# A change to a kernel

A Trainium2 kernel in Tile. Each change is traced through the code before it is run; then its result is given, and at the end why.

## The inputs

From the reference program:

~~~python
D_MODEL = 1024
BATCH = 1
SEQ = 1024
DEPTH = 1
DEC_BATCH = 1
DEC_SEQ = 64
PAST_LEN = 128
CHUNK = 64
Q_BLOCK = 128
A_HEADS = 4
A_HEAD_DIM = 128
A_WIDTH = A_HEADS * A_HEAD_DIM
B_HEADS = 4
B_HEAD_DIM = 64
B_WIDTH = B_HEADS * B_HEAD_DIM
C_GROUPS = 4
C_GROUP_DIM = 64
C_WIDTH = C_GROUPS * C_GROUP_DIM
POOL_WINDOWS = (2, 4, 8, 16)
POOL_STATE = 15
D_MIX = A_WIDTH + B_WIDTH + C_WIDTH
SPLIT_SIZES = (A_WIDTH, A_WIDTH, A_WIDTH, A_WIDTH, B_WIDTH, B_WIDTH, B_WIDTH, B_WIDTH, C_WIDTH, C_WIDTH)
D_IN = 4 * A_WIDTH + 4 * B_WIDTH + 2 * C_WIDTH
N_MEM = 256
X_HEADS = 4
X_HEAD_DIM = D_MODEL // X_HEADS
EPS = 1e-6
kernel_name = 'hybrid_stream_encoder_step'
F32 = jnp.float32
_drawn_inputs = setup_inputs
def setup_inputs(seed: int = 0) -> dict:
    key = jax.random.key(seed)
    ks = jax.random.split(key, 24)
    def nrm(k, shape, scale=1.0):
        return jax.random.normal(k, shape, F32) * scale
    def gain(k, shape, s=0.05):
        return 1.0 + s * jax.random.normal(k, shape, F32)
    return {
        'x_prompt': nrm(ks[0], (BATCH, SEQ, D_MODEL)),
        'x_sample': nrm(ks[1], (DEC_BATCH, DEC_SEQ, D_MODEL)),
        'mem_prompt': nrm(ks[2], (BATCH, N_MEM, D_MODEL)),
        'cache_sb_k': nrm(ks[3], (DEPTH, DEC_BATCH, PAST_LEN, B_HEADS, B_HEAD_DIM)),
        'cache_sb_v': nrm(ks[4], (DEPTH, DEC_BATCH, PAST_LEN, B_HEADS, B_HEAD_DIM)),
        'state_hgrn': nrm(ks[5], (DEPTH, DEC_BATCH, A_HEADS, A_HEAD_DIM, A_HEAD_DIM), 0.3),
        'state_pool': nrm(ks[6], (DEPTH, DEC_BATCH, POOL_STATE, C_WIDTH)),
        'cache_mem_k': nrm(ks[7], (DEPTH, DEC_BATCH, N_MEM, X_HEADS, X_HEAD_DIM)),
        'cache_mem_v': nrm(ks[8], (DEPTH, DEC_BATCH, N_MEM, X_HEADS, X_HEAD_DIM)),
        'norm_mix_pre': gain(ks[9], (DEPTH, D_MODEL)),
        'norm_mix_post': gain(ks[10], (DEPTH, D_MODEL)),
        'w_in': nrm(ks[11], (DEPTH, D_MODEL, D_IN), D_MODEL ** -0.5),
        'hgrn_lb_logits': nrm(ks[12], (DEPTH, A_WIDTH), 0.5),
        'hgrn_onorm_g': gain(ks[13], (DEPTH, A_WIDTH)),
        'w_pool': nrm(ks[14], (DEPTH, C_GROUPS, C_GROUP_DIM, C_GROUP_DIM), C_GROUP_DIM ** -0.5),
        'pool_scale': gain(ks[15], (DEPTH, C_WIDTH), 0.1),
        'w_out': nrm(ks[16], (DEPTH, D_MIX, D_MODEL), D_MIX ** -0.5),
        'norm_x_pre': gain(ks[17], (DEPTH, D_MODEL)),
        'norm_x_post': gain(ks[18], (DEPTH, D_MODEL)),
        'norm_mem': gain(ks[19], (DEPTH, D_MODEL)),
        'w_xq': nrm(ks[20], (DEPTH, D_MODEL, D_MODEL), D_MODEL ** -0.5),
        'w_xk': nrm(ks[21], (DEPTH, D_MODEL, D_MODEL), D_MODEL ** -0.5),
        'w_xv': nrm(ks[22], (DEPTH, D_MODEL, D_MODEL), D_MODEL ** -0.5),
        'w_xo': nrm(ks[23], (DEPTH, D_MODEL, D_MODEL), D_MODEL ** -0.5),
    }
def setup_inputs(seed=0):
    import zlib
    import numpy as np
    out = dict(_drawn_inputs(seed))
    spreads = {}
    factors = {'cache_sb_k': 3.301, 'state_hgrn': 7.858}
    for name, (base, spread) in spreads.items():
        noise = np.random.default_rng([zlib.crc32(name.encode()), seed]).standard_normal(out[name].shape)
        drawn = base * np.exp(spread * noise) if base else spread * noise
        out[name] = __import__('jax').numpy.asarray(drawn.astype(out[name].dtype))
    for name, factor in factors.items():
        out[name] = (out[name] * factor).astype(out[name].dtype)
    return out
~~~

## The kernel

This version passes the check below. Parts that the changes do not touch are left out, as marked.

~~~python
from contextlib import ExitStack
import concourse.bass as bass
import concourse.tile as tile
from concourse import mybir
from concourse.masks import make_identity
from concourse._compat import with_exitstack
F32 = mybir.dt.float32
F32R = mybir.dt.float32r
BF16 = mybir.dt.bfloat16
AF = mybir.ActivationFunctionType
ALU = mybir.AluOpType
AX = mybir.AxisListType
P = 128
D = 1024
KT = D // P
SEQ = 1024
SMP = 64
T = SEQ + SMP
NT = 9
NMEM = 256
EPS = 1e-6
QSCALE = 128 ** -0.5
NEG = -1e30
# ... lines 24 to 29 stand in the diff
COL = dict(aq=0, af=512, ai=1024, ag=1536, bq=2048, bk=2304, bv=2560, bg=2816, cu=3072, cg=3328)
def _rows(i):
    return P if i < 8 else SMP
class Sched:
    class Task:
        def __init__(self, gen, name):
            self.gen, self.name, self.dep, self.wait = gen, name, {}, None
    def __init__(self):
        self.t = dict(PE=0.0, ACT=0.0, DVE=0.0, POOL=0.0)
        self.tasks, self.cur, self.done = [], None, {}
    def op(self, eng, cost):
        d = self.cur.dep if self.cur is not None else {}
        start = max([self.t[eng]] + [v for e, v in d.items() if e != eng])
        self.t[eng] = start + cost
        d[eng] = start + cost + LAT
        return d[eng]
    def fresh(self, **dep):
        self.cur.dep = dict(dep)
    def spawn(self, gen, name):
        t = Sched.Task(gen, name)
        t.dep = dict(self.cur.dep) if self.cur is not None else {}
        self.tasks.insert(len(self.tasks) - 1 if self.tasks else 0, t)
    def ready(self, t):
        if t.wait is not None:
            if t.wait not in self.done:
                return None
            return max([self.done[t.wait]] + [v for e, v in t.dep.items() if e != "PE"])
        return max([0.0] + [v for e, v in t.dep.items() if e != "PE"])
    def run(self, main):
        self.tasks.append(Sched.Task(main, "main"))
        while self.tasks:
# ... lines 61 to 70 left out
            assert best is not None, [(t.name, t.wait) for t in self.tasks]
            if best.wait is not None:
                best.dep["EV"] = self.done[best.wait]
                best.wait = None
            self.cur = best
            try:
                best.wait = next(best.gen)
            except StopIteration:
                self.done[best.name] = max([0.0] + list(best.dep.values()))
                self.tasks.remove(best)
            self.cur = None
@with_exitstack
# ... lines 83 to 89 stand in the diff
    s_sb_k, s_sb_v, s_hgrn, s_pool,
):
    nc = tc.nc
    PE, ACT, DVE, POOL, SP = nc.tensor, nc.scalar, nc.vector, nc.gpsimd, nc.sync
    xp, xs = x_prompt[0], x_sample[0]
    def xrows(i):
        return xp[i * P:(i + 1) * P, :] if i < 8 else xs[:, :]
    def yrows(i):
        return y_prompt[0, i * P:(i + 1) * P, :] if i < 8 else y_sample[0]
    class TP:
        def __init__(self, name, side):
            self.cm = tc.tile_pool(name=name, bufs=1, side=side, reuse_waits="tile")
            self.p = self.cm.__enter__()
        def __call__(self, shape, dt, tag, bufs=1):
            return self.p.tile(shape, dt, tag=tag, name=tag, bufs=bufs)
        def close(self):
            self.cm.__exit__(None, None, None)
    const = TP("const", "left")
    keep = TP("keep", "left")
    wpool = TP("wpool", "right")
    ps = ctx.enter_context(tc.tile_pool(name="ps", bufs=1, space=bass.MemoryType.PSUM))
    dram = ctx.enter_context(tc.tile_pool(name="scratch", bufs=1, space=bass.MemoryType.DRAM))
    x1d = dram.tile([T, D], F32, name="x1d")
# ... lines 113 to 118 stand in the diff
        return ps.tile([P, 512], F32, tag="tp", name="tp", bufs=2)
    def ps_hg():
        return ps.tile([P, 512], F32, tag="hg", name="hg", bufs=3)
    def free(ap):
        n = 1
        for d in ap.shape[1:]:
            n *= d
        return n
    def mm(out, lhsT, rhs, start, stop, cost=None):
        n, m = free(rhs), free(lhsT)
        if cost is None:
            if lhsT.dtype == F32:
                cost = 0.04 if m <= 32 and n <= 32 else max(0.125 if m <= 64 else 0.22, n / 600.0)
            else:
                cost = max(0.113 if m > 64 else 0.06, n / 2400.0 + 0.005)
        sch.op("PE", cost)
        PE.matmul(out, lhsT=lhsT, rhs=rhs, start=start, stop=stop, skip_group_check=True)
    def tr(out, in_, n):
# ... lines 137 to 143 stand in the diff
        DVE.tensor_tensor(out=out, in0=a, in1=b, op=op)
    def stt(out, a, s, b, op0, op1):
        sch.op("DVE", 0.07 + free(out) / 960.0)
        DVE.scalar_tensor_tensor(out=out, in0=a, scalar=s, in1=b, op0=op0, op1=op1)
    def tsc(out, a, s, op):
        sch.op("DVE", 0.07 + free(out) / 1920.0)
        DVE.tensor_scalar(out=out, in0=a, scalar1=s, scalar2=None, op0=op)
    def copy(out, a):
        sch.op("DVE", 0.07 + free(out) / 960.0)
        DVE.tensor_copy(out, a)
    def sub(out, a, b):
        tt(out, a, b, ALU.subtract)
    def urgent():
# ... lines 157 to 168 stand in the diff
        SP.dma_start(t, src[0:1, :].broadcast_to([P, D]))
        return t
    def wload(src):
        raw = wpool([P, KT, P], F32, "wraw", 2)
        SP.dma_start(raw, src)
        return raw
    def split(src, hi, lo):
        act(hi, src, AF.Copy)
        sub(lo, src, hi.bitcast(F32))
    wready = {}
    def wblock(src):
        save, sch.cur = sch.cur, Sched.Task(None, "w")
        with urgent():
            raw = wload(src)
# ... lines 183 to 185 left out
        dep, sch.cur = sch.cur.dep, save
        return hi, lo, dict(dep)
    def small():
        return const([P, 8], F32, "small", 8)
    def rstd_of(ssq, n, inv, w=1):
        r = small()
        sch.op("POOL", 0.6)
        POOL.tensor_scalar(out=r[:n, :w], in0=ssq, scalar1=inv, scalar2=EPS, op0=ALU.mult, op1=ALU.add)
        POOL.tensor_tensor(out=r[:n, :w], in0=r[:n, :w], in1=mhalf[:n, :w], op=ALU.pow)
        return r
    def norm_rows(src, n, gain, hn):
        ssq = small()
        act(hn[:n], src, AF.Square, accum_out=ssq[:n, 0:1])
        r = rstd_of(ssq[:n, 0:1], n, 1.0 / D)
        stt(hn[:n], src, r[:n, 0:1], gain[:n], ALU.mult, ALU.mult)
    def transpose_split(hn, n, half, dhi, dlo, c0):
        pt = ps_tp().rearrange("p (k t) -> p k t", t=P)
        for k in range(4):
            kk = half * 4 + k
            tr(pt[:, k, :n], hn[:n, kk * P:(kk + 1) * P], n)
        ks = slice(half * 4, half * 4 + 4)
        split(pt[:, :, :n], dhi[:, ks, c0:c0 + n], dlo[:, ks, c0:c0 + n])
    def mm3(out, ops, every=0):
        n, cnt = len(ops), 0
        for i, (ahi, alo, bhi, blo) in enumerate(ops):
            mm(out, ahi, bhi, i == 0, False)
            mm(out, ahi, blo, False, False)
            mm(out, alo, bhi, False, i == n - 1)
            cnt += 3
            if every and cnt >= every and i < n - 1:
                cnt = 0
                yield None
    def run(gen):
        for _ in gen:
            pass
    def c_parts(t0, n):
        full = n // P
        out = [(t0 // P, 0, full, P)]
# ... lines 224 to 253 stand in the diff
        reset, fmask, blkmask, onorm = hgc
        groups = [(0, 512, P, 0), (512, 512, P, 4), (SEQ, SMP, SMP, 8)]
        S0 = hp([P, P], F32, "S0", 1)
        SP.dma_start(S0, state_hgrn[0, 0, h])
        ctxs = {}
        def prep(gi):
            t0, width, csz, v0 = groups[gi]
            nch = width // csz
            lf, lk, qq = logf[:, t0:t0 + width], lnk[:, t0:t0 + width], q[:, t0:t0 + width]
            def g(tag, bufs=1):
                return hp([P, 512], F32, tag, bufs)[:, :width]
            G = g("G", 2)
            sch.op("DVE", 0.07 + width / 480.0)
            DVE.tensor_tensor_scan(G, reset[:, :width], lf, 0.0, ALU.mult, ALU.add)
            M = g("M")
# ... lines 269 to 271 left out
            for b in LEVELS:
# ... lines 273 to 276 left out
                ev, gv, mv, qv = [x.rearrange("p (n two b) -> p n two b", two=2, b=b) for x in (e, G, M, qq)]
# ... lines 278 to 294 left out
            Qh = g("Qh")
# ... lines 296 to 298 left out
        def pe1(gi):
            t0, width, csz, v0 = groups[gi]
            nch, nq = width // csz, csz // 32
            x = ctxs[gi]
            E, k, qf, qq = x["E"], x["k"], x["qf"], x["qq"]
            AT = hp([P, 4, P], F32, "AT", 1)
            for c0 in range(0, nch, 2):
# ... lines 306 to 318 left out
                dg = hp([P, 2, 32], F32, "dg", 2)
# ... lines 320 to 326 left out
            for c in range(nch):
# ... lines 328 to 330 left out
                for s in range(0, csz, 64):
                    mm(pA[s:s + 32, c, s + 32:s + 64], E[32][:, o + s:o + s + 32], E[32][:, o + s + 32:o + s + 64],
                       True, True)
            if csz == P:
                act(AT[0:64, :nch, 64:128], pA[0:64, :nch, 64:128], AF.Copy)
            for s in range(0, csz, 64):
                act(AT[s:s + 32, :nch, s + 32:s + 64], pA[s:s + 32, :nch, s + 32:s + 64], AF.Copy)
            pk = ps_tp()
            for c in range(nch):
                tr(pk[:csz, c * P:(c + 1) * P], x["Kh"][:, c * csz:(c + 1) * csz], P)
# ... lines 341 to 366 stand in the diff
                act(o_sb[:csz, c, :], pO[:csz, c, :], AF.Square, accum_out=ssq[:csz, c:c + 1])
            r = rstd_of(ssq[:csz, :nch], csz, 1.0 / P, nch)
# ... lines 369 to 375 stand in the diff
            o_sb = ctxs[gi]["o"]
            pT = ps_tp().rearrange("p (c t) -> p c t", t=P)
            for c in range(nch):
                tr(pT[:, c, :csz], o_sb[:csz, c, :], csz)
            i0 = t0 // P
            cs = C[:, i0:i0 + nch, h, :csz]
            stt(cs, pT[:, :nch, :csz], onorm[:, h:h + 1], cs, ALU.mult, ALU.mult)
        prep(0)
        yield None
# ... lines 385 to 404 stand in the diff
        units = []
        for pair in range(2):
            for i in range(NT):
# ... lines 408 to 411 left out
                for pi, (s0, s1) in enumerate(ps_):
                    units.append(dict(pair=pair, i=i, base=base, s0=s0, n=s1 - s0, first=pi == 0,
                                      last=pi == len(ps_) - 1, prev=[None, None]))
# ... lines 415 to 461 left out
        def values(u):
            (qh, ql), (kh, kl), vb, cv = ops[u["pair"]]
            i, n, nq = u["i"], u["n"], _rows(u["i"])
            npc = (n + P - 1) // P
            po = ps_hg() if u["first"] else u["before"]["po"]
            u["po"] = po
            for c in range(npc):
                for e in range(2):
                    own = slice(64 * e, 64 * e + 64)
                    first, last = u["first"] and c == 0, u["last"] and c == npc - 1
                    if i < 8:
                        mm(po[own, :nq], vb[:, u["s0"] // P + c, own], u["wT"][e][:, c, :], first, last, 0.147)
                    elif c == 0:
                        mm(po[own, :nq], cv[:, own], u["wT"][e][:, 0, :nq], first, last, 0.1)
                    else:
                        mm(po[own, :nq], vb[:SMP, 8, own], u["wT"][e][:SMP, 1, :nq], first, last, 0.1)
            if u["last"]:
                cs = C[:, i, 4 + u["pair"], :nq]
                tt(cs, po[:, :nq], cs, ALU.mult)
                sch.done[("sb", u["pair"], i)] = sch.t["DVE"] + LAT
        nu = len(units)
        for k in range(nu + 2):
            if k < nu:
                if units[k]["pair"] == 1 and units[k - 1]["pair"] == 0:
                    yield "bv1"
                ready = dict(sch.cur.dep)
                scores(units[k])
            if 0 <= k - 2 < nu:
                values(units[k - 2])
# ... lines 491 to 497 stand in the diff
        hhi, hlo = hT[c]
        yield from mm3(o[:, :n], [(wb[0][:, k], wb[1][:, k], hhi[:, k, :n], hlo[:, k, :n]) for k in range(KT)], every)
        cur["o"] = o
    def gate_out(o, k, t0, n):
        for (i0, off, cnt, w) in c_parts(t0, n):
            act(C[:, i0:i0 + cnt, k, :w], o[:, off:off + cnt * w].rearrange("p (i t) -> p i t", t=w), AF.Silu)
    def token_major(src, dst):
        for i0 in range(0, NT, 4):
            pt = ps_tp().rearrange("p (c t) -> p c t", t=P)
            cn = min(NT, i0 + 4) - i0
            n = _rows(i0)
            for i in range(i0, i0 + cn):
                tr(pt[:n, i - i0, :], src[:, i * P:i * P + n], P)
            act(dst[:n, i0:i0 + cn, :], pt[:n, :cn, :], AF.Copy)
# ... lines 512 to 550 stand in the diff
        POOL.memset(negmask, 0.0)
        POOL.affine_select(out=negmask, in_=negmask, pattern=[[-1, P]], compare_op=ALU.is_gt,
                           fill=NEG, base=0, channel_multiplier=1)
        cur["masks"] = (identb, negmask)
        reset = const([P, 512], F32, "reset")
        POOL.memset(reset, 1.0)
        POOL.memset(reset.rearrange("p (c t) -> p c t", t=P)[:, :, 0:1], 0.0)
        blkmask = const([P, 4], F32, "blkmask")
        POOL.memset(blkmask, 0.0)
        for i in range(4):
            POOL.memset(blkmask[32 * i:32 * i + 32, i:i + 1], 1.0)
        fmask = const([P, 6, 32], F32, "fmask")
# ... lines 563 to 571 left out
        POOL.affine_select(out=fmask[0:32, 5, :], in_=fmask[0:32, 5, :], pattern=[[-1, 32]],
                           compare_op=ALU.not_equal, fill=QSCALE, base=0, channel_multiplier=1)
# ... lines 574 to 577 left out
        for ct in range(2):
            POOL.iota(invcnt[:, ct, :], pattern=[[1, 16]], base=1, channel_multiplier=0,
                      allow_small_or_imprecise_dtypes=True)
            for g in range(2):
                w = float(2 << (2 * ct + g))
                rs = slice(64 * g, 64 * g + 64)
                POOL.memset(invw[rs, ct:ct + 1], 1.0 / w)
                POOL.tensor_scalar(out=invcnt[rs, ct, :], in0=invcnt[rs, ct, :], scalar1=w, scalar2=None, op0=ALU.min)
        DVE.reciprocal(invcnt, invcnt)
        onorm = const([P, 4], F32, "onorm")
        SP.dma_start(onorm, hgrn_onorm_g)
        pscale = const([P, 2], F32, "pscale")
        SP.dma_start(pscale, pool_scale)
        wpl = const([P, 2, P], F32, "wpl")
        POOL.memset(wpl, 0.0)
# ... lines 593 to 613 stand in the diff
                    SP.dma_start(p_mem_k[rs, :], raw)
                    SP.dma_start(mkd[rs, :], raw)
                else:
                    def mv_out(raw, rs):
                        yield None
# ... lines 619 to 634 stand in the diff
                    yield f"hgrn{j - 2}"
                L = pool([P, T], F32, "L", 2)
                fl = pool([P, T], F32, "fl", 2)
            elif kind == "aq":
                q = pool([P, T], F32, "q", 2)
            elif kind == "ai":
                if j >= 1:
                    yield f"v{j - 1}"
                vT = pool([P, T], F32, "vT", 1)
                V = pool([P, NT, P], F32, "V", 1)
            elif kind == "cu":
# ... lines 646 to 651 stand in the diff
                SP.dma_start(u[:, so - 15:so], state_pool[j * P:(j + 1) * P, :])
            elif kind == "bq":
                qh = pool([P, T], F32R, "qh", 2)
                ql = pool([P, T], F32R, "ql", 2)
            elif kind == "bk":
                kh = pool([P, KEYS], F32R, "kh", 2)
                kl = pool([P, KEYS], F32R, "kl", 2)
                ck = pool([P, P], F32, "ck", 1)
                SP.dma_start(ck, cache_sb_k[j * P:(j + 1) * P, :])
                split(ck, kh[:, SEQ:SEQ + P], kl[:, SEQ:SEQ + P])
# ... lines 662 to 667 stand in the diff
                sch.fresh(**wb[2])
                yield from proj(wb, c, hT)
                o = cur["o"]
                n1 = min(n, SEQ - t0)
                with urgent():
                    if kind == "af":
                        act(L[:, t0:t0 + n], o[:, :n], AF.Abs)
                        copy(fl[:, t0:t0 + n], o[:, :n])
                    elif kind == "aq":
                        act(q[:, t0:t0 + n], o[:, :n], AF.Silu)
                    elif kind == "ai":
                        copy(vT[:, t0:t0 + n], o[:, :n])
                    elif kind == "ag":
                        gate_out(o, j, t0, n)
# ... lines 682 to 688 stand in the diff
                            copy(u[:, so:so + SMP], o[:, n1:n])
                    elif kind == "bq":
                        split(o[:, :n], qh[:, t0:t0 + n], ql[:, t0:t0 + n])
                    elif kind == "bk":
                        split(o[:, :n1], kh[:, t0:t0 + n1], kl[:, t0:t0 + n1])
                        if n1 < n:
                            split(o[:, n1:n], kh[:, SEQ + P:], kl[:, SEQ + P:])
                        act(kr[:, t0:t0 + n], o[:, :n], AF.Copy)
                    elif kind == "bv":
                        act(vr[:, t0:t0 + n], o[:, :n], AF.Copy)
            if kind == "af":
                act(L, L, AF.Exp, scale=-1.0)
                act(L, L, AF.Ln, bias=1.0)
                stt(L, fl, 0.0, L, ALU.min, ALU.subtract)
                sub(fl, L, fl)
                st["logf"], st["lnk"] = L, fl
            elif kind == "aq":
                st["q"] = q
            elif kind == "ai":
                def v_tm(vT, V, j):
                    yield None
                    if j >= 1:
                        yield f"hgrn{j - 1}"
# ... lines 712 to 719 stand in the diff
                s1 = pool([P, tot], F32, "s1", 1)
                s2 = pool([P, tot], F32, "s2", 1)
                lo = 1
                tt(s1[:, lo:], u[:, lo:], u[:, lo - 1:tot - 1], ALU.add)
# ... lines 724 to 726 left out
                for lev in range(nlev):
                    lo += shift
                    if lev == nlev - 1:
                        tt(b[64:P, lo:], a[64:P, lo:], a[64:P, lo - shift:tot - shift], ALU.add)
                        copy(b[0:64, lo:], a[0:64, lo:])
                    else:
                        tt(b[:, lo:], a[:, lo:], a[:, lo - shift:tot - shift], ALU.add)
                    a, b = b, a
                    shift *= 2
                stt(b[:, 0:SEQ], a[:, pad:pad + SEQ], invw[:, j:j + 1], u[:, pad:pad + SEQ], ALU.mult, ALU.subtract)
# ... lines 737 to 758 stand in the diff
                pool = TP("sb", "right")
            elif kind == "bq":
                st["bq"] = (qh, ql)
            elif kind == "bk":
                SP.dma_start(p_sb_k[j * P:(j + 1) * P, :], kr[:, 0:SEQ])
                SP.dma_start(s_sb_k[j * P:(j + 1) * P, :], kr[:, SEQ:T])
                st["bk"] = (kh, kl)
            elif kind == "bv":
                vb = pool([P, NT, P], F32, "vb", 2)
                cv = pool([P, P], F32, "cv", 2)
                SP.dma_start(cv, cache_sb_v[0, 0, :, 2 * j:2 * j + 2, :])
                def bv_tm(vr, vb, j, ops):
                    yield None
                    token_major(vr, vb)
                    cs = slice(j * P, (j + 1) * P)
# ... lines 774 to 783 left out
        big = TP("wout", "left")
        def load_wide(src, tiles, halves):
            save, sch.cur = sch.cur, Sched.Task(None, "w")
            for half in halves:
                hi, lo = tiles[half]
                for cb in range(4):
                    with urgent():
                        raw = wload(src[half * 4 + cb])
                        cs = slice(cb * P, (cb + 1) * P)
                        act(hi[:, :, cs], raw, AF.Copy)
                        sub(lo[:, :, cs], raw, hi[:, :, cs].bitcast(F32))
            dep, sch.cur = dict(sch.cur.dep), save
# ... lines 796 to 802 stand in the diff
                ahi = wpool([P, KT, P], F32R, "whi", 2)
                alo = wpool([P, KT, P], F32R, "wlo", 2)
                split(C[:, i, :, :n], ahi[:, :, :n], alo[:, :, :n])
            sch.cur.dep.update(wdep)
            yield None
            pp = []
            for half in range(2):
                p = ps_mm()
                yield from mm3(p[:n, :], [(ahi[:, k, :n], alo[:, k, :n], w[half][0][:, k, :], w[half][1][:, k, :])
# ... lines 812 to 814 left out
        def wide_norm(i, pp, gain, res, out):
            n = _rows(i)
            ssq = small()
            for half in range(2):
                cs = slice(half * 512, half * 512 + 512)
                act(out[:, cs], pp[half][:n, :], AF.Square, accum_out=ssq[:n, half:half + 1])
            sch.op("POOL", 0.2)
            POOL.tensor_tensor(out=ssq[:n, 2:3], in0=ssq[:n, 0:1], in1=ssq[:n, 1:2], op=ALU.add)
            r = rstd_of(ssq[:n, 2:3], n, 1.0 / D)
            for half in range(2):
                cs = slice(half * 512, half * 512 + 512)
                stt(out[:, cs], pp[half][:n, :], r[:n, 0:1], gain[:n, cs], ALU.mult, ALU.mult)
                tt(out[:, cs], out[:, cs], res[:, cs], ALU.add)
        for i in range(NT):
            n = _rows(i)
            sch.fresh()
            yield ("sb", 0, i)
            yield ("sb", 1, i)
            xt = wpool([P, D], F32, "wraw", 2)
            SP.dma_start(xt[:n], xrows(i))
            yield from wide(i, wo, wdep)
            with urgent():
# ... lines 837 to 862 stand in the diff
            mx = small()
            sch.op("DVE", 0.07 + 256 / 960.0)
            DVE.tensor_reduce(out=mx[:n, 0:1], in_=sc, axis=AX.X, op=ALU.max, negate=True)
            e = xq([P, NMEM], F32, "e", 4)
            act(e[:n], sc, AF.Exp, bias=mx[:n, 0:1], accum_out=mx[:n, 1:2])
            sch.op("DVE", 0.07)
            DVE.reciprocal(mx[:n, 2:3], mx[:n, 1:2])
            tsc(e[:n], e[:n], mx[:n, 2:3], ALU.mult)
            return e
        def cross(h, c, qhi, qlo, qs, kv):
            t0, n = CHUNKS[c]
# ... lines 874 to 901 left out
            i0 = t0 // P
            for dt in range(2):
                o = ps_hg()
                cs = slice(dt * P, dt * P + P)
# ... lines 906 to 916 left out
        for h in range(4):
            def load_kv(h):
                kr = xq([P, 2, NMEM], F32, "kraw", 1)
# ... lines 920 to 934 left out
            for c, (t0, n) in enumerate(CHUNKS):
# ... lines 936 to 952 left out
                if prev is not None:
                    save = dict(sch.cur.dep)
                    yield prev
                    sch.fresh(**save)
                sch.spawn(cross(h, c, qhi, qlo, qs, kv), f"cross{h}{c}")
                prev = f"cross{h}{c}"
        h2p.close()
        big = TP("wxo", "right")
        wx = [(big([P, KT, 512], F32R, f"wxhi{h}"), big([P, KT, 512], F32R, f"wxlo{h}")) for h in range(2)]
        wdep = load_wide(w_xo, wx, range(2))
        yield prev
# ... lines 964 to 978 stand in the diff
        sch.run(main())
# ... lines 980 to 986 stand in the diff
         ((256, 1024), 'float32'), ((1, 1, 1024, 4, 64), 'float32'),
         ((1, 1, 4, 128, 128), 'float32'), ((256, 15), 'float32'),
         ((1024, 256), 'float32'), ((1, 1, 256, 4, 256), 'float32'),
         ((256, 64), 'float32'), ((1, 1, 64, 4, 64), 'float32'),
# ... lines 991 to 997 stand in the diff
        a = a[0].reshape(k // P, P, n // P, P).transpose(2, 1, 0, 3)
    elif name == 'cache_sb_k':
        a = a[0, 0].reshape(P, 256).T
    elif name == 'state_pool':
        a = a[0, 0].T
    elif name == 'cache_mem_k':
        a = a[0, 0].transpose(1, 2, 0)
    return np.ascontiguousarray(a)
def lay_out(i, a):
# ... lines 1007 to 1009 left out
    elif i in (5, 11):
        a = a.T.reshape(1, 1, 15, 256)
    elif i == 6:
        a = a.T.reshape(1, 1, NMEM, 4, 256)
    return np.ascontiguousarray(a)
def kernel(**inputs):
    import numpy as _np
    import concourse.bacc as _bacc
    import concourse.tile as _tile
    from concourse import mybir as _mybir
    from concourse.bass_utils import run_bass_kernel_spmd as _run
# ... lines 1021 to 1031 stand in the diff
        dt = _mybir.dt.from_np(_np.dtype(dtype))
        args.append(nc.dram_tensor(f"out_{i}_dram", shape, dt, kind="ExternalOutput").ap())
    with _tile.TileContext(nc) as tc:
        hybrid_step(tc, *args)
    r = _run(nc, [arrays], core_ids=[0])
    return tuple(lay_out(i, r.results[0][f"out_{i}_dram"]) for i in range(len(_OUTS)))
~~~

## The check

Each version is built for the chip and then run in the instruction-level simulator with its race detector on. The run must end, and the outputs must be finite and agree with the reference within bounds. A version can fail by a data race, a semaphore race, a deadlock, NaN or inf, wrong values, a read of memory that it has not written, or a refusal by the build. The simulator fills memory that was never written with NaN and refuses most reads of bytes that still belong to an earlier tile. Tile gives a tile its slot at its first write; tiles of one tag take their slots in the order in which the code first writes them, while other ready work may be reordered; a deadlock over slots is found when the kernel is built. The race detector takes semaphore waits and drains, with what follows from them, as order. Queue order serves between TensorE's matmuls and transposes, except in the row-tile case below; on another engine it does not order a compute instruction's write after an earlier compute instruction's read, whatever the distance. It also counts as data races, when nothing orders them, two engines on one PSUM bank and 32-partition quadrant, reads included; two matmuls from different row tiles of one tiling mode into one bank and quadrant; and two Pool instructions in which different Q7 cores both read or both write the same 16 partitions, the cores being counted from each operand's start partition. A wait on an engine's compute instruction covers its earlier compute instructions. Most reads of SBUF or PSUM bytes last written under another tensor's name are refused, padding included.

## Change 1, to the kernel above

~~~diff
--- before.py
+++ after.py
@@ -24,6 +24,7 @@
 CHUNKS = ((0, 384), (384, 384), (768, 320))
 LAT = 0.25
 URGENT = 1500
+TABLE = {AF.Exp: 0, AF.Sigmoid: 2, AF.Ln: 5, AF.Silu: 18}
 LEVELS = (64, 32, 16, 8, 4, 2)
 FINE = (16, 8, 4, 2)
 KEYS = SEQ + P + SMP
@@ -83,7 +84,7 @@
 def hybrid_step(
     ctx: ExitStack,
     tc: tile.TileContext,
-    x_prompt, x_sample, xT, mem_prompt, cache_sb_k, cache_sb_v, state_hgrn, state_pool,
+    x_prompt, x_sample, mem_prompt, cache_sb_k, cache_sb_v, state_hgrn, state_pool,
     cache_mem_k, cache_mem_v, norm_mix_pre, norm_mix_post, w_in, hgrn_onorm_g,
     w_pool, pool_scale, w_out, norm_x_pre, norm_x_post, norm_mem, w_xq, w_xk, w_xv, w_xo,
     y_prompt, y_sample, p_sb_k, p_sb_v, p_hgrn, p_pool, p_mem_k, p_mem_v,
@@ -113,6 +114,7 @@
     mkd = dram.tile([D, NMEM], F32, name="mkd")
     mvd = dram.tile([NMEM, D], F32, name="mvd")
     sch = Sched()
+    cur = {}
     def ps_mm():
         return ps.tile([P, 512], F32, tag="mm", name="mm", bufs=3)
     def ps_tp():
@@ -137,7 +139,11 @@
         sch.op("PE", 0.11)
         PE.transpose(out, in_, ident[:n, :n])
     def act(out, in_, func, **kw):
-        sch.op("ACT", 0.2 + free(in_) / 1200.0)
+        t = TABLE.get(func)
+        sw = 1.3 if t is not None and t != cur.get("table") else 0.0
+        if t is not None:
+            cur["table"] = t
+        sch.op("ACT", 0.2 + sw + free(in_) / 1200.0)
         ACT.activation(out, in_, func, **kw)
     def tt(out, a, b, op):
         sch.op("DVE", 0.07 + free(out) / 960.0)
@@ -157,12 +163,8 @@
         return tc.high_priority(offset=URGENT)
     ident = const([P, P], F32, "ident")
     make_identity(nc, ident)
-    gcol = const([P, KT], F32, "gcol")
-    SP.dma_start(gcol, norm_mix_pre)
     mhalf = const([P, 4], F32, "mhalf")
     POOL.memset(mhalf, -0.5)
-    ones = const([P, P], F32, "ones")
-    POOL.memset(ones, 1.0)
     C = keep([P, NT, KT, P], F32, "C")
     def load_gain(pool, src, tag="gain", bufs=1):
         t = pool([P, D], F32, tag, bufs)
@@ -224,30 +226,15 @@
         if n % P:
             out.append((t0 // P + full, full * P, 1, n % P))
         return out
-    def prep_x(c, hhi, hlo, pool):
-        t0, n = CHUNKS[c]
-        xc = pool([P, KT, 384], F32, "xc", 1)
-        SP.dma_start(xc[:, :, :n], xT[:, :, t0:t0 + n])
-        dgs = []
-        nt = (n + P - 1) // P
-        for i in range(nt):
-            w = _rows(t0 // P + i)
-            xt = pool([P, D], F32, "xt", 3)
-            SP.dma_start(xt[:w], xrows(t0 // P + i))
-            ssq = small()
-            act(xt[:w], xt[:w], AF.Square, accum_out=ssq[:w, 0:1])
-            r = rstd_of(ssq[:w, 0:1], w, 1.0 / D)
-            dg = pool([P, P], F32, "dg", 3)
-            tsc(dg[:w, :w], ident[:w, :w], r[:w, 0:1], ALU.mult)
-            dgs.append((dg, w))
+    def prep_x(i, hT, g1, pool):
+        n = _rows(i)
+        xt = pool([P, D], F32, "xt", 3)
+        SP.dma_start(xt[:n], xrows(i))
+        hn = pool([P, D], F32, "hn", 2)
+        norm_rows(xt[:n], n, g1, hn)
         yield None
-        rb = ps_hg()
-        for i, (dg, w) in enumerate(dgs):
-            mm(rb[:, i * P:i * P + w], ones[:w, :], dg[:w, :w], True, True)
-        for k in range(KT):
-            stt(xc[:, k, :n], xc[:, k, :n], gcol[:, k:k + 1], rb[:, :n], ALU.mult, ALU.mult)
-        for k in range(0, KT, 4):
-            split(xc[:, k:k + 4, :n], hhi[:, k:k + 4, :n], hlo[:, k:k + 4, :n])
+        for half in range(2):
+            transpose_split(hn, n, half, hT[i // 3][0], hT[i // 3][1], (i % 3) * P)
     def hgrn(h, st, hp, hgc):
         yield f"v{h}"
         logf, lnk, q, V = st["logf"], st["lnk"], st["q"], st["V"]
@@ -341,26 +328,33 @@
             Kt = hp([P, 512], F32, "Kt")
             act(Kt[:csz, :nch * P], pk[:csz, :nch * P], AF.Copy)
             x["AT"], x["Kt"] = AT, Kt
-        def pe2(gi, S):
+        def pe2a(gi, S):
             t0, width, csz, v0 = groups[gi]
             nch = width // csz
             x = ctxs[gi]
-            AT, Kt, Qh = x["AT"], x["Kt"], x["Qh"]
             pS = ps_hg().rearrange("p (c t) -> p c t", t=P)
             for c in range(nch):
-                mm(pS[:, c, :], Kt[:csz, c * P:(c + 1) * P], V[:csz, v0 + c, :], True, True)
-            pO = ps_hg().rearrange("p (c t) -> p c t", t=P)
+                mm(pS[:, c, :], x["Kt"][:csz, c * P:(c + 1) * P], V[:csz, v0 + c, :], True, True)
+            x["S"] = [S]
             for c in range(nch):
-                o = c * csz
-                mm(pO[:csz, c, :], AT[:csz, c, :csz], V[:csz, v0 + c, :], True, S is None)
-                if S is not None:
-                    mm(pO[:csz, c, :], Qh[:, o:o + csz], S, False, True)
-                Sn = hp([P, P], F32, "S", 5)
+                Sn = hp([P, P], F32, "S", 6)
                 if S is None:
                     copy(Sn, pS[:, c, :])
                 else:
                     stt(Sn, S, x["eL"][:, c:c + 1], pS[:, c, :], ALU.mult, ALU.add)
                 S = Sn
+                x["S"].append(S)
+        def pe2b(gi):
+            t0, width, csz, v0 = groups[gi]
+            nch = width // csz
+            x = ctxs[gi]
+            AT, Qh = x["AT"], x["Qh"]
+            pO = ps_hg().rearrange("p (c t) -> p c t", t=P)
+            for c in range(nch):
+                o, S = c * csz, x["S"][c]
+                mm(pO[:csz, c, :], AT[:csz, c, :csz], V[:csz, v0 + c, :], True, S is None)
+                if S is not None:
+                    mm(pO[:csz, c, :], Qh[:, o:o + csz], S, False, True)
             o_sb = hp([P, 4, P], F32, "o_sb", 1)
             ssq = small()
             for c in range(nch):
@@ -369,7 +363,6 @@
             tt(o_sb[:csz, :nch, :], pO[:csz, :nch, :], r[:csz, :nch].unsqueeze(2).broadcast_to([csz, nch, P]),
                ALU.mult)
             x["o"] = o_sb
-            return S
         def pe3(gi):
             t0, width, csz, v0 = groups[gi]
             nch = width // csz
@@ -385,20 +378,25 @@
         pe1(0)
         prep(1)
         yield None
-        S = pe2(0, None)
+        pe2a(0, None)
         yield None
+        pe2b(0)
         pe1(1)
         prep(2)
         yield None
+        pe2a(1, ctxs[0]["S"][-1])
+        yield ("ag", h)
         pe3(0)
-        S = pe2(1, S)
-        SP.dma_start(p_hgrn[0, 0, h], S)
         yield None
+        pe2b(1)
+        SP.dma_start(p_hgrn[0, 0, h], ctxs[1]["S"][-1])
         pe1(2)
         yield None
         pe3(1)
-        S = pe2(2, S0)
-        SP.dma_start(s_hgrn[0, 0, h], S)
+        pe2a(2, S0)
+        yield None
+        pe2b(2)
+        SP.dma_start(s_hgrn[0, 0, h], ctxs[2]["S"][-1])
         yield None
         pe3(2)
     def sb_all(ops, pool):
@@ -491,7 +489,6 @@
             if 0 <= k - 1 < nu:
                 weights_T(units[k - 1])
             yield None
-    cur = {}
     def proj(wb, c, hT, every=6):
         t0, n = CHUNKS[c]
         o = ps_mm()
@@ -512,39 +509,43 @@
     def main():
         big = TP("hT", "left")
         hT = [(big([P, KT, n], F32R, f"hhi{c}"), big([P, KT, n], F32R, f"hlo{c}")) for c, (_, n) in enumerate(CHUNKS)]
-        memp = TP("mem", "right")
-        mhi = memp([P, KT, NMEM], F32R, "mhi")
-        mlo = memp([P, KT, NMEM], F32R, "mlo")
-        mts = []
-        for i in range(2):
-            xt = memp([P, D], F32, "mt", 2)
-            SP.dma_start(xt, mem_prompt[0, i * P:(i + 1) * P, :])
-            mts.append(xt)
-        gm = load_gain(memp, norm_mem)
-        names = [("mk", i) for i in range(KT)] + [("mv", i) for i in range(KT)]
-        names += [("cu", 0), ("cg", 0), ("cu", 1), ("cg", 1)]
+        pool = TP("start", "right")
+        g1 = load_gain(pool, norm_mix_pre, "g1")
+        names = [("cu", 0), ("cu", 1)]
+        names += [("mk", i) for i in range(KT)] + [("mv", i) for i in range(KT)]
         for h in range(4):
             names += [("af", h), ("aq", h), ("ai", h), ("ag", h)]
-        names += [("bg", 0), ("bg", 1), ("bq", 0), ("bk", 0), ("bv", 0), ("bq", 1), ("bk", 1), ("bv", 1)]
+        names += [("cg", 0), ("cg", 1), ("bg", 0), ("bg", 1)]
+        names += [("bq", 0), ("bk", 0), ("bv", 0), ("bq", 1), ("bk", 1), ("bv", 1)]
         wq = {}
         def prefetch(i):
             if i < len(names):
                 kind, j = names[i]
                 src = w_xk[j] if kind == "mk" else w_xv[j] if kind == "mv" else w_in[COL[kind] // P + j]
                 wq[i] = wblock(src)
+        def prep_all():
+            for i in range(NT):
+                sch.fresh()
+                yield from prep_x(i, hT, g1, pool)
+                if i % 3 == 2:
+                    sch.done[("x", i // 3)] = max(sch.cur.dep.values())
+                yield None
+            gm = load_gain(pool, norm_mem, "g1")
+            for i in range(2):
+                sch.fresh()
+                xt = pool([P, D], F32, "xt", 3)
+                SP.dma_start(xt, mem_prompt[0, i * P:(i + 1) * P, :])
+                hn = pool([P, D], F32, "hn", 2)
+                norm_rows(xt, P, gm, hn)
+                yield None
+                for half in range(2):
+                    transpose_split(hn, P, half, mhi, mlo, i * P)
+            sch.done["mem"] = max(sch.cur.dep.values())
+        mhi = pool([P, KT, NMEM], F32R, "mhi")
+        mlo = pool([P, KT, NMEM], F32R, "mlo")
+        sch.spawn(prep_all(), "prep")
         prefetch(0)
-        for i in range(2):
-            hn = wpool([P, D], F32, "wraw", 2)
-            norm_rows(mts[i], P, gm, hn)
-            for half in range(2):
-                transpose_split(hn, P, half, mhi, mlo, i * P)
         prefetch(1)
-        def prep_all():
-            for c in range(3):
-                yield from prep_x(c, hT[c][0], hT[c][1], memp)
-                sch.done[("x", c)] = max(sch.cur.dep.values())
-                yield None
-        sch.spawn(prep_all(), "prep")
         identb = const([P, P], BF16, "identb")
         make_identity(nc, identb)
         negmask = const([P, P], BF16, "negmask")
@@ -593,21 +594,22 @@
         for g in range(4):
             rs = slice(64 * (g % 2), 64 * (g % 2) + 64)
             SP.dma_start(wpl[rs, g // 2, rs], w_pool[0, g])
-        pool = None
         st, sbops = {}, {}
         for bi, (kind, j) in enumerate(names):
             wb = wq.pop(bi)
-            prefetch(bi + 2 if bi else 2)
+            prefetch(bi + 2)
             sch.fresh(**wb[2])
             yield None
             if kind in ("mk", "mv"):
                 if kind == "mv" and j >= 2:
                     yield f"mv{j - 2}"
+                if (kind, j) == ("mk", 0):
+                    yield "mem"
                 o = ps_mm()
                 yield from mm3(o[:, :NMEM], [(wb[0][:, k], wb[1][:, k], mhi[:, k, :], mlo[:, k, :])
                                              for k in range(KT)], 6)
                 rs = slice(j * P, (j + 1) * P)
-                raw = memp([P, NMEM], F32, "mraw", 2)
+                raw = pool([P, NMEM], F32, "mraw", 2)
                 with urgent():
                     copy(raw, o[:, :NMEM])
                 if kind == "mk":
@@ -619,16 +621,17 @@
                         pt = ps_tp().rearrange("p (c t) -> p c t", t=P)
                         for mt in range(2):
                             tr(pt[:, mt, :], raw[:, mt * P:(mt + 1) * P], P)
-                        tm = memp([P, 2, P], F32, "mtm", 2)
+                        tm = pool([P, 2, P], F32, "mtm", 2)
                         act(tm, pt[:, 0:2, :], AF.Copy)
                         SP.dma_start(p_mem_v[0, 0].rearrange("(i p) h d -> p i (h d)", p=P)[:, :, rs], tm)
                         SP.dma_start(mvd[:, rs].rearrange("(i p) c -> p i c", p=P), tm)
                     sch.spawn(mv_out(raw, rs), f"mv{j}")
                 if (kind, j) == ("mv", KT - 1):
-                    yield ("x", 2)
+                    yield "prep"
+                    yield "pool1"
                     yield "mv7"
-                    memp.close()
-                    pool = TP("pooling", "right")
+                    pool.close()
+                    pool = TP("hgrn", "right")
                 continue
             if kind == "af":
                 if j >= 2:
@@ -646,6 +649,8 @@
                 pad = 16
                 so = pad + SEQ + pad
                 tot = so + SMP
+                if j == 1:
+                    yield "pool0"
                 u = pool([P, tot], F32, "u", 1)
                 DVE.memset(u[:, 0:pad], 0.0)
                 DVE.memset(u[:, pad + SEQ:pad + SEQ + 1], 0.0)
@@ -662,6 +667,9 @@
                 kr = pool([P, T], F32, "kr", 1)
             elif kind == "bv":
                 vr = pool([P, T], F32, "kr", 1)
+            elif kind == "cg":
+                yield f"hgrn{1 + j}"
+                tg = pool([P, T], F32, "L", 2)
             for c, (t0, n) in enumerate(CHUNKS):
                 sch.fresh(**wb[2])
                 yield ("x", c)
@@ -682,7 +690,10 @@
                     elif kind == "bg":
                         gate_out(o, 4 + j, t0, n)
                     elif kind == "cg":
-                        gate_out(o, 6 + j, t0, n)
+                        act(tg[:, t0:t0 + n], o[:, :n], AF.Silu)
+                        for (i0, off, cnt, w) in c_parts(t0, n):
+                            cs = C[:, i0:i0 + cnt, 6 + j, :w]
+                            tt(cs, cs, tg[:, t0 + off:t0 + off + cnt * w].rearrange("p (i t) -> p i t", t=w), ALU.mult)
                     elif kind == "cu":
                         copy(u[:, pad + t0:pad + t0 + n1], o[:, :n1])
                         if n1 < n:
@@ -712,8 +723,9 @@
                     token_major(vT, V)
                 sch.spawn(v_tm(vT, V, j), f"v{j}")
                 st["V"] = V
+                sch.spawn(hgrn(j, dict(st), pool, (reset, fmask, blkmask, onorm)), f"hgrn{j}")
             elif kind == "ag":
-                sch.spawn(hgrn(j, dict(st), pool, (reset, fmask, blkmask, onorm)), f"hgrn{j}")
+                sch.done[("ag", j)] = max(sch.cur.dep.values())
             elif kind == "cu":
                 for (c0, dst) in ((pad + SEQ - 15, p_pool), (so + SMP - 15, s_pool)):
                     SP.dma_start(dst[j * P:(j + 1) * P, :], u[:, c0:c0 + 15])
@@ -737,22 +749,15 @@
                 tt(b[:, 0:16], a[:, pad:pad + 16], invcnt[:, j, :], ALU.mult)
                 sub(b[:, 0:16], b[:, 0:16], u[:, pad:pad + 16])
                 stt(b[:, SEQ:T], a[:, so:so + SMP], invw[:, j:j + 1], u[:, so:so + SMP], ALU.mult, ALU.subtract)
-                st["dd"] = b
-            elif kind == "cg":
                 def pooled(dd, j):
                     yield None
                     for (t0, n) in CHUNKS:
                         y = ps_hg()
                         mm(y[:, :n], wpl[:, j, :], dd[:, t0:t0 + n], True, True)
                         for (i0, off, cnt, w) in c_parts(t0, n):
-                            cs = C[:, i0:i0 + cnt, 6 + j, :w]
-                            stt(cs, y[:, off:off + cnt * w].rearrange("p (i t) -> p i t", t=w),
-                                pscale[:, j:j + 1], cs, ALU.mult, ALU.mult)
-                sch.spawn(pooled(st["dd"], j), f"pool{j}")
-                if j == 1:
-                    yield "pool1"
-                    pool.close()
-                    pool = TP("hgrn", "right")
+                            tsc(C[:, i0:i0 + cnt, 6 + j, :w],
+                                y[:, off:off + cnt * w].rearrange("p (i t) -> p i t", t=w), pscale[:, j:j + 1], ALU.mult)
+                sch.spawn(pooled(b, j), f"pool{j}")
             elif kind == "bg" and j == 1:
                 yield "hgrn3"
                 pool.close()
@@ -796,7 +801,27 @@
             return dep
         wo = [(big([P, KT, 512], F32R, f"wohi{h}"), big([P, KT, 512], F32R, f"wolo{h}")) for h in range(2)]
         wdep = load_wide(w_out, wo, range(2))
-        g2 = load_gain(pool, norm_mix_post, "kr")
+        g2 = load_gain(big, norm_mix_post)
+        h2 = {}
+        def open_h2():
+            pool.close()
+            h2["pool"] = h2p = TP("h2T", "right")
+            h2["hT"] = [(h2p([P, KT, n], F32R, f"hhi{c}"), h2p([P, KT, n], F32R, f"hlo{c}"))
+                        for c, (_, n) in enumerate(CHUNKS)]
+            g3 = load_gain(h2p, norm_x_pre)
+            def prep_h2(hT):
+                for i in range(NT):
+                    n = _rows(i)
+                    sch.fresh()
+                    yield ("x1", i)
+                    hn = wpool([P, D], F32, "wraw", 2)
+                    norm_rows(C[:n, i].rearrange("p k t -> p (k t)"), n, g3, hn)
+                    yield None
+                    for half in range(2):
+                        transpose_split(hn, n, half, hT[i // 3][0], hT[i // 3][1], (i % 3) * P)
+                    if i % 3 == 2:
+                        sch.done[("h2", i // 3)] = max(sch.cur.dep.values())
+            sch.spawn(prep_h2(h2["hT"]), "h2")
         def wide(i, w, wdep):
             n = _rows(i)
             with urgent():
@@ -837,26 +862,12 @@
                 wide_norm(i, cur["pp"], g2, xt[:n], C[:n, i].rearrange("p k t -> p (k t)"))
             SP.dma_start(x1d[i * P:i * P + n, :], C[:n, i].rearrange("p k t -> p (k t)"))
             sch.done[("x1", i)] = max(sch.cur.dep.values())
-            if i == NT - 1:
-                pass
-        yield "sb"
-        pool.close()
-        h2p = TP("h2T", "right")
-        hT = [(h2p([P, KT, n], F32R, f"hhi{c}"), h2p([P, KT, n], F32R, f"hlo{c}")) for c, (_, n) in enumerate(CHUNKS)]
-        g3 = load_gain(h2p, norm_x_pre)
-        def prep_h2():
-            for i in range(NT):
-                n = _rows(i)
-                sch.fresh()
-                yield ("x1", i)
-                hn = wpool([P, D], F32, "wraw", 2)
-                norm_rows(C[:n, i].rearrange("p k t -> p (k t)"), n, g3, hn)
-                yield None
-                for half in range(2):
-                    transpose_split(hn, n, half, hT[i // 3][0], hT[i // 3][1], (i % 3) * P)
-                if i % 3 == 2:
-                    sch.done[("h2", i // 3)] = max(sch.cur.dep.values())
-        sch.spawn(prep_h2(), "h2")
+            if not h2 and "sb" in sch.done:
+                open_h2()
+        if not h2:
+            yield "sb"
+            open_h2()
+        hT, h2p = h2["hT"], h2["pool"]
         big.close()
         xq = TP("xattn", "left")
         def softmax_rows(sc, n):
@@ -964,15 +975,37 @@
         xq.close()
         fin = TP("fin", "left")
         g4 = load_gain(fin, norm_x_post)
-        for i in (0, 1, 2, 3, 4, 5, 8, 6, 7):
+        def finish(i, pp, last=False):
             n = _rows(i)
-            sch.fresh()
             xt = fin([P, D], F32, "x1t", 3)
             SP.dma_start(xt[:n], x1d[i * P:i * P + n, :])
             yo = fin([P, D], F32, "yo", 3)
+            wide_norm(i, pp, g4, xt[:n], yo[:n])
+            for half in range(2):
+                cs = slice(half * 512, half * 512 + 512)
+                SP.dma_start(yrows(i)[:, cs], yo[:n, cs])
+        sch.fresh()
+        sides = []
+        for i in range(2):
+            ahi = wpool([P, KT, P], F32R, "whi", 2)
+            alo = wpool([P, KT, P], F32R, "wlo", 2)
+            split(C[:, i], ahi, alo)
+            sides.append((ahi, alo))
+        sch.cur.dep.update(wdep)
+        yield None
+        pps = {0: [], 1: []}
+        for half in range(2):
+            for i in range(2):
+                p = ps_mm() if half == 0 else ps_hg()
+                yield from mm3(p, [(sides[i][0][:, k], sides[i][1][:, k], wx[half][0][:, k, :], wx[half][1][:, k, :])
+                                   for k in range(KT)], 6)
+                pps[i].append(p)
+        for i in range(2):
+            finish(i, pps[i])
+        for i in (2, 3, 4, 5, 8, 6, 7):
+            sch.fresh()
             yield from wide(i, wx, wdep)
-            wide_norm(i, cur["pp"], g4, xt[:n], yo[:n])
-            SP.dma_start(yrows(i), yo[:n])
+            finish(i, cur["pp"])
         fin.close()
         big.close()
     with tc.manual_schedule(engines={mybir.EngineType.PE}):
@@ -980,7 +1013,7 @@
     wpool.close()
     keep.close()
     const.close()
-_INS = ['x_prompt', 'x_sample', 'xT', 'mem_prompt', 'cache_sb_k', 'cache_sb_v', 'state_hgrn', 'state_pool',
+_INS = ['x_prompt', 'x_sample', 'mem_prompt', 'cache_sb_k', 'cache_sb_v', 'state_hgrn', 'state_pool',
         'cache_mem_k', 'cache_mem_v', 'norm_mix_pre', 'norm_mix_post', 'w_in', 'hgrn_onorm_g',
         'w_pool', 'pool_scale', 'w_out', 'norm_x_pre', 'norm_x_post', 'norm_mem', 'w_xq', 'w_xk', 'w_xv', 'w_xo']
 _OUTS = [((1, 1024, 1024), 'float32'), ((1, 64, 1024), 'float32'),
@@ -991,7 +1024,7 @@
          ((1, 1, 4, 128, 128), 'float32'), ((256, 15), 'float32')]
 def lay_in(name, a):
     import numpy as np
-    if name in ('norm_mix_pre', 'hgrn_onorm_g', 'pool_scale'):
+    if name in ('hgrn_onorm_g', 'pool_scale'):
         a = a[0].reshape(-1, P).T
     elif name in ('w_in', 'w_out', 'w_xq', 'w_xk', 'w_xv', 'w_xo'):
         k, n = a.shape[1], a.shape[2]
@@ -1021,11 +1054,7 @@
     nc = _bacc.Bacc("TRN2", target_bir_lowering=False, num_devices=1)
     arrays, args = {}, []
     for name in _INS:
-        if name == 'xT':
-            a = _np.concatenate([_np.asarray(inputs['x_prompt'])[0], _np.asarray(inputs['x_sample'])[0]], 0)
-            a = _np.ascontiguousarray(a.T.reshape(KT, P, T).transpose(1, 0, 2))
-        else:
-            a = lay_in(name, _np.asarray(inputs[name]))
+        a = lay_in(name, _np.asarray(inputs[name]))
         arrays[f"in_{name}_dram"] = a
         args.append(nc.dram_tensor(f"in_{name}_dram", a.shape, _mybir.dt.from_np(a.dtype), kind="ExternalInput").ap())
     for i, (shape, dtype) in enumerate(_OUTS):
~~~

### Trace

1. Hunks, in order.
 - `TABLE` is a cost dictionary used by `act`; `cur` moves up.
 - `xT` leaves the signature, `_INS` and `kernel`; `norm_mix_pre` loses its `lay_in` transposition; `gcol` and `ones` go.
 - `prep_x` now normalises rows with `g1`, then transposes into `hT` (tags `xt` 3, `hn` 2).
 - `pe2` splits into `pe2a` (state, `S` 5 to 6) and `pe2b` (output). `hgrn` is spawned at `ai` and waits for `("ag", h)`.
 - `mem` and `pooling` merge into pool `start`; `cu` moves first, `cg` last. `pooled` writes `C`, and `cg` multiplies by `tg`, which uses tag `L`.
 - `g2` moves into `wout`; `open_h2` may run inside the loop; the tail does rows 0 and 1 half by half in `mm` and `hg` banks.

2. Names. `cur = {}` stands before any `act`. `_INS` and the signature both read `x_prompt, x_sample, mem_prompt, ...`. `norm_mix_pre` is now (1, 1024), which suits `src[0:1, :].broadcast_to([P, D])`. `mhi` is bound after `def prep_all` but before the first `yield` of `main`, and a generator body starts only after that. Closed.

3. `prep_x`. i=0 writes columns 0..127 of chunk 0; i=4 columns 128..255 of chunk 1; i=8 has n=64 and writes columns 256..319 of chunk 2, whose width is 320. `sch.done[("x", i // 3)]` is set at i=2, 5, 8, after the split. `hn[:n]` is written by the Square and by `stt` before `tr`. The second `g1` gain is written after all nine `norm_rows` in the code, so its one slot releases. `mk` 0 yields `"mem"`, set after both memory blocks. Closed.

4. The start pool. Do `u`, `s1`, `s2`, each with one slot, collide? cu1 runs `yield "pool0"` before `u = pool(...)`, and pool0 is the last reader of `b`. `wpl`, `invw` and `invcnt` are filled before the loop. The close follows `"prep"`, `"pool1"` and `"mv7"`. `mv_out` now looks up `pool` late; mv6 is not awaited by name, as before, but it is spawned ahead of mv7 with earlier dependencies. The selection lines are left out, so this stays a slight risk.
 Bytes: old 16384+8192+4096+2048+2048+12288+12288+1536 = 58880. New: g1 4096, xt 12288, hn 8192, mhi and mlo 16384, mraw 2048, mtm 2048, u 4544, s1 and s2 9088 = 58688. It shrinks.

5. `pe2a`/`pe2b` slots. pe2a(0) makes S1..S4; pe2b(0) reads S1..S3; pe2a(1) makes S5..S8, where S7 and S8 take the slots of S1 and S2, read earlier on PE. pe2b(1) reads S4..S7; pe2a(2) makes S9 in the slot of S3. AT: pe1(1) follows pe2b(0), and pe1(2) follows pe2b(1). Kt: pe1(1) follows pe2a(0). `o_sb`: pe3(0) precedes pe2b(1), and pe3(1) precedes pe2b(2). `Qh` has one slot: Qh(2) in prep(2) waits for pe2b(1), and pe2a(1), pe3(0) and pe2b(1) need no Qh(2). In pO each group finishes before the next start; the Trainium skill says `first_mm` clears bits over the bank, not data, so finished columns stay. `hgrn` pool +512, const −512−32: net −32. Closed.

6. The gate. `pe3(0)` reads the gate in `C[..., h, ...]`; `yield ("ag", h)` stands before it, and that key is set after all three `gate_out` calls. `ag` of the same head waits for nothing in that hgrn. No cycle in `Sched`.

7. `tg` on tag `L`. L0..L3 alternate slots, so cg0's `tg` takes L2's slot, whose reader is hgrn2, while the code waits only for `hgrn1`. Is that a deadlock or an overwrite? The slot is given at the first write, after L2's release, so there is no overwrite, only a wait on later code. cg0's three chunks take the three `mm` slots, filled by PE with no need of `tg`. The next user of `mm` is cg1, which yields `"hgrn2"` first; hgrn uses `hg` and `tp`. So PE reaches hgrn2's matmuls and L2 releases.

8. The same for cg1 and L3. After cg1's three chunks, bg0's chunk 0 needs an `mm` slot, freed by cg1's Silu into `tg`, which, if it takes L3's slot, needs every read of L3. Do the reads of L3 need later PE work? The printed read of `lf` is the scan into `G`, with two slots: scans 0 and 1 go at once, and scan 2 needs G(0) released. G(0)'s printed reads are in prep(0), whose buffers come from hgrn2, complete in code before cg1's matmuls. DVE is not under the manual schedule, so scan 2 can pass blocked work. The chain ends without hgrn3's PE. Lines 269 to 298 are left out; another read of `lf` there, into a tile freed by PE, could turn this into a deadlock if `tg` gets no other slot than L3's. On the printed lines it closes.

9. `cg` arithmetic. `pooled` writes y·pscale, then `tt` multiplies by Silu: the same product as before. For chunk 768 the parts are (6, 0, 2, 128) and (8, 256, 1, 64), reading `tg` 768..1023 and 1024..1087, all just written. `tsc` takes one PSUM input with a [P,1] scalar on VectorE, which is legal.

10. `open_h2`. x1 rows are awaited by `("x1", i)`. Tag `wraw`, two slots: main holds at most one unread `xt`, prep_h2 at most one unread `hn`, and each allocates its next only after issuing the last reads of its previous one; no slot cycle.
 Space with `wout` still open: wout 65536+4096 = 69632; h2T 69632+4096 = 73728; C 36864; wpool 24576; const by printed tiles about 5408 (512+32+256+256+256+2048+32+768+32+128+32+32+1024). Sum 210208, against about 208 KiB as the Trainium skill's SBUF page gives it. It fits by about 2,600. The `sb` pool beside the 4096 wider `wout` cannot be totalled, since lines 415 to 461 are left out; `wout` with `g2` is exactly as large as the `hT` that stood there before.

11. The tail. Rows 0 and 1 take both `whi` and both `wlo` slots; two `mm` and two `hg` tiles hold four banks within three and three. `pps[i]` is [half 0, half 1], as `wide_norm` expects. `finish` writes both halves of `yo` before the DMAs. Row 8 has n=64 in `xt`, `yo` and `yrows`. Closed.

12. Weighing. No certain fault is met. The riskiest new access is the Silu into `tg` on tag `L`, closed for cg0 by cg1's `yield f"hgrn{1 + j}"` and for cg1 on the printed lines only, by the scan being the printed reader of `lf`. Remaining doubt: a slot deadlock through the hidden lines of `prep`, then space in the `sb` phase. The forecast is a pass.

Verdict before the run: it passes the check (chance of passing: 75 in 100).

### Result

The version passed the check.

## Why change 1 passed

A near version was refused by the build:

~~~text
ValueError: Not enough space for pool "hgrn" with 73.8125 kb per partition, max_allocated=0 in MemoryType.SB. There was 71.5625 kb per partition left
  Pool allocated at kernel.py:103
  line 1062, in kernel: hybrid_step(tc, *args)
~~~

From that version to this one:

~~~diff
--- before.py
+++ after.py
@@ -668,4 +668,7 @@
             elif kind == "bv":
                 vr = pool([P, T], F32, "kr", 1)
+            elif kind == "cg":
+                yield f"hgrn{1 + j}"
+                tg = pool([P, T], F32, "L", 2)
             for c, (t0, n) in enumerate(CHUNKS):
                 sch.fresh(**wb[2])
@@ -688,9 +691,8 @@
                         gate_out(o, 4 + j, t0, n)
                     elif kind == "cg":
-                        tg = wpool([P, 384], F32, "gate", 2)
-                        act(tg[:, :n], o[:, :n], AF.Silu)
+                        act(tg[:, t0:t0 + n], o[:, :n], AF.Silu)
                         for (i0, off, cnt, w) in c_parts(t0, n):
                             cs = C[:, i0:i0 + cnt, 6 + j, :w]
-                            tt(cs, cs, tg[:, off:off + cnt * w].rearrange("p (i t) -> p i t", t=w), ALU.mult)
+                            tt(cs, cs, tg[:, t0 + off:t0 + off + cnt * w].rearrange("p (i t) -> p i t", t=w), ALU.mult)
                     elif kind == "cu":
                         copy(u[:, pad + t0:pad + t0 + n1], o[:, :n1])
~~~

The place nearest to breaking is space in the `hgrn` pool, which shares SBUF with `hT`, `C`, `wpool` and `const`. The postponed `cg` gate needs a temporary. In this version the line `tg = pool([P, T], F32, "L", 2)` takes it from a tag that `af` already uses with the same shape, dtype and two slots, so no bytes are added.

The near version wrote `tg = wpool([P, 384], F32, "gate", 2)`. That is 384 x 4 x 2 = 3072 bytes, 3 KiB, held while `wpool` is open. The message asks 73.8125 KiB for `hgrn` with 71.5625 left, 2.25 KiB short. Giving back 3 KiB leaves 74.5625, so the pool fits with 0.75 KiB. The rule comes from the message: an opened pool must fit in the space left. The arithmetic comes from the code.

Sharing "L" creates a wait on its older tiles. `yield f"hgrn{1 + j}"` orders the tasks: `hgrn1` before `cg` 0, `hgrn2` before `cg` 1. At `cg` 0, `hgrn2` may still use its L; the three `mm` slots hold the three chunks until that L is released. The run found no slot deadlock.

On a chip. No chip run of this version is shown, and a pass in the simulator leaves that open.

The trace in hindsight. Step 7 closed the slot wait on tag "L" for `cg` 0; step 8 closed the one for `cg` 1 on the printed lines only. The `hgrn` space, where the near version broke, was met only in step 5 as "net −32"; that difference is right, but the real margin, 768 bytes by the message, was never formed.
Step 4 is false in "u 4544, s1 and s2 9088 = 58688": `tot` is 16 + 1024 + 16 + 64 = 1120, so `u` takes 4480 bytes, `s1` and `s2` together 8960, and the sum is 58496. The pool still shrinks from 58880.
Step 1 is loose in "`cg` last": eight blocks, from `bg` 0 to `bv` 1, follow it in `names`, as step 8 reads.
Steps 4, 8 and 10 met left-out lines. The result settles the late lookup of `pool` in `mv_out`, the slot deadlock and the space of the `sb` phase.

To carry over. When a reordered stage needs a new temporary, add its bytes, slots included, to the sum of the pools open together with the one that holds it. If it borrows a tag instead, check that the earlier tiles of that tag can be released before work queued behind the new writer needs it.
